# A change to a kernel

A Trainium2 kernel in raw Bass. Each change is traced through the code before it is run; then its result is given, and at the end why.

## The inputs

From the reference program:

~~~python
D_MODEL = 1024
BATCH = 1
SEQ = 1024
DEPTH = 1
CONV_WIDTH = D_MODEL // 2
RWKV_WIDTH = D_MODEL - CONV_WIDTH
RWKV_HEAD = 64
RWKV_HEADS = RWKV_WIDTH // RWKV_HEAD
CONV_K = 31
DECAY_LORA = 64
A_LORA = 64
GATE_LORA = 160
D_FF = 2816
FFN_CONV_K = 3
N_RWKV_IN = 3 * RWKV_WIDTH + DECAY_LORA + A_LORA + GATE_LORA
N_IN = 2 * CONV_WIDTH + N_RWKV_IN
RWKV_SPLITS = (RWKV_WIDTH, 2 * RWKV_WIDTH, 3 * RWKV_WIDTH,
               3 * RWKV_WIDTH + DECAY_LORA, 3 * RWKV_WIDTH + DECAY_LORA + A_LORA)
RMS_EPS = 1e-6
LN_EPS = 1e-5
LNX_EPS = 64e-5
DEPTH_2 = 2
HEAD_DIM = 64
ATTN_WIDTH = D_MODEL
N_Q_HEADS = ATTN_WIDTH // HEAD_DIM
N_KV_HEADS = N_Q_HEADS // 4
Q_PER_KV = N_Q_HEADS // N_KV_HEADS
KV_WIDTH = N_KV_HEADS * HEAD_DIM
WINDOW = 128
ATTN_BLOCK = 128
D_INNER = D_MODEL
SSM_HEAD_DIM = 64
N_SSM_HEADS = D_INNER // SSM_HEAD_DIM
N_SSM_GROUPS = 2
SSM_HEADS_PER_GROUP = N_SSM_HEADS // N_SSM_GROUPS
D_STATE = 128
CONV_WIDTH_2 = 4
CHUNK = 128
RMS_EPS_2 = 1e-5
def setup_inputs(seed=0):
    out = dict(first_inputs(seed))
    for name, value in second_inputs(seed + 1).items():
        if name != "x":
            out[name + "_2"] = value
    return out
def setup_inputs(seed=0):
    import zlib
    import numpy as np
    out = dict(_drawn_inputs(seed))
    spreads = {}
    factors = {'mix_post_g': 3.131,
     'conv_dw_b': 6.601,
     'conv_ln_g': 3.947,
     'conv_ln_b': 8.0,
     'w2': 4.409,
     'k_k': 4.347,
     'k_a': 3.777,
     'lnx_g': 5.781,
     'lnx_b': 8.0,
     'ffn_pre_g': 2.762,
     'ffn_post_g': 3.897,
     'ffn_dw_b': 6.919,
     'conv_b_2': 5.768,
     'd_skip_2': 2.752,
     'ssm_norm_w_2': 8.0,
     'sinks_2': 5.386}
    for name, (base, spread) in spreads.items():
        noise = np.random.default_rng([zlib.crc32(name.encode()), seed]).standard_normal(out[name].shape)
        drawn = base * np.exp(spread * noise) if base else spread * noise
        out[name] = __import__('jax').numpy.asarray(drawn.astype(out[name].dtype))
    for name, factor in factors.items():
        out[name] = (out[name] * factor).astype(out[name].dtype)
    return out
~~~

## The kernel

This version passes the check below. Parts that the changes do not touch are left out, as marked.

~~~python
from collections import namedtuple
from contextlib import ExitStack
import numpy as np
import concourse.bass as bass
from concourse import mybir
F32 = mybir.dt.float32
F32R = mybir.dt.float32r
ACT = mybir.ActivationFunctionType
ALU = mybir.AluOpType
AX = mybir.AxisListType.X
P = 128
T = 1024
D = 1024
TT = T // P
KT = D // P
# ... lines 16 to 20 left out
HD = 64
# ... lines 22 to 33 left out
DI = 1024
SH = DI // HD
SG = 2
# ... lines 37 to 68 left out
    block = (r // BLK) == (n // BLK)
# ... lines 70 to 85 left out
def alloc(m, ctx, name, shape, dtype=F32):
    m.tensors += 1
    return ctx.enter_context(m.nc.sbuf_tensor(f"{name}_sb{m.tensors}", shape, dtype))
# ... lines 89 to 92 left out
    def __init__(self, nc, t):
        self.nc, self.t = nc, t
        self.ctx = ExitStack()
        self.tensors = 0
        self.phases = 0
        self.used = []
# ... lines 99 to 101 left out
    m.PS = m.ctx.enter_context(nc.psum_tensor("PS", [P, 8, 512], F32))
    m.cols = sb("cols", [P, NCOLS])
# ... lines 104 to 106 left out
    m.small = sb("small", [P, 64])
    m.silu_c = sb("silu_c", [P, KT])
    m.HT = None
    m.col = lambda name, k=0, n=1: m.cols[:, COLS[name][0] + k:COLS[name][0] + k + n]
    m.const = lambda name: m.consts[:, CONSTS[name][0]:CONSTS[name][0] + CONSTS[name][1]]
    return m
class Chain:
    def __init__(self, eng, sem):
        self.eng, self.sem, self.n = eng, sem, 0
    def __call__(self, ins):
        self.n += 1
        ins.then_inc(self.sem, 1)
        self.eng.wait_ge(self.sem, self.n)
def phase(m, names):
    m.phases += 1
    handles = [m.nc.alloc_semaphore(f"{n}_{m.phases}") for n in names.split()]
    m.used += handles
    return namedtuple("Signals", names)(*handles)
# ... lines 125 to 130 left out
    def __init__(self, m, s, sub, slots, bank, row):
        self.m, self.s, self.sub, self.slots, self.bank, self.row = m, s, sub, slots, bank, row
        self.k_in = [s.k_in0, s.k_in1, s.k_in2, s.k_in3, s.k_in4, s.k_in5, s.k_in6, s.k_in7]
    def load(self, sp, k):
        at = 3 * D * self.sub
# ... lines 136 to 144 left out
    def move(self, act):
        act.wait_ge(self.s.rows, 1)
        self.m.nc.scalar.copy(self.row, self.m.PS[:, self.bank, :]).then_inc(self.s.rows_out, 1)
# ... lines 148 to 156 left out
        both = m.small[:, 32:32 + 2 * KT]
        turned = m.PS[:, self.bank, :].rearrange("p (c g a) -> p g c a", c=4, g=4)[:, :, :, 0]
# ... lines 159 to 166 left out
def bank2(m, b, rows=P):
    return m.PS[0:rows, 2 * b:2 * b + 2, :].rearrange("p a b -> p (a b)")
# ... lines 169 to 171 left out
    def __init__(self, m, src, norm, HH, HL, X, ev, ada_room=None):
        self.m, self.src, self.norm, self.HH, self.HL = m, src, norm, HH, HL
        self.X, self.ev = X, ev.rearrange("p (a b) -> p a b", a=2)
        self.s = s = phase(m, self.signals + (self.ada_signals if ada_room else ""))
        self.x_in = [s.in0, s.in1, s.in2, s.in3, s.in4, s.in5, s.in6, s.in7]
        self.ada = AdaRows(m, s, norm, ada_room[:-1], KT - 1, ada_room[-1]) if ada_room else None
        self.rstd, self.eps = m.small[:, TT:2 * TT], m.small[:, 2 * TT:2 * TT + 1]
        self.sums = m.small[:, 0:TT]
# ... lines 180 to 184 left out
    def sync(self, sp, first_weights=None):
# ... lines 186 to 276 left out
def half_product(m, pe, WH, WL, HH, HL, bank, half, ready=None):
# ... lines 278 to 285 left out
    nc, t, PS = m.nc, m.t, m.PS
# ... lines 287 to 294 left out
        block = ctx.enter_context(nc.Block())
# ... lines 296 to 303 left out
        rows = width
# ... lines 305 to 307 left out
        pair = lambda n: n % 4
# ... lines 309 to 421 left out
    nc, t, PS = m.nc, m.t, m.PS
    QW = 2 * P
    SLOTS = 3
    with ExitStack() as ctx:
        SQ = alloc(m, ctx, "squares", [P, 2, T])
# ... lines 427 to 438 left out
        block = ctx.enter_context(nc.Block())
        R = lambda q: RKQ[:, q]
        K = lambda q: RKQ[:, CT + q]
        Q = lambda q: RKQ[:, 2 * CT + q]
        eps = m.small[:, 0:1]
        both = m.small[:, 32:32 + 2 * KT]
        rows = lambda g: slice(32 * g, 32 * g + 32)
        part = lambda g: slice(QW * g, QW * (g + 1))
        pair = lambda n: PS[:, 2 * n:2 * n + 2, :].rearrange("p a b -> p (a b)")
        wide = lambda n: PS[:, 2 * n:2 * n + 2, :]
# ... lines 449 to 477 left out
            def spread(n, q, src, sem, count):
                pick = m.const("headpick")[:, q * P:(q + 1) * P]
                for a in range(2):
                    for b in range(2):
                        g = 2 * b + a
                        last = pe.matmul(PS[:, 2 * n + b, part(a)], pick[rows(g)], src[rows(g)], start=True, stop=True)
                    last.then_inc(sem, 1)
                    if a == 0:
                        pe.wait_ge(sem, count)
# ... lines 487 to 583 left out
            def square(q):
                if q >= 2:
                    act.wait_ge(s.ss, q - 1)
                nc.scalar.activation(SQ[:, q % 2], K(q), ACT.Square, scale=m.col("k_k", q)).then_inc(s.sq, 1)
# ... lines 588 to 591 left out
            def exps(q):
                act.wait_ge(s.scan, q + 1)
                act.wait_ge(s.kmod, min(q + 3, CT))
                if q >= 2:
                    act.wait_ge(s.ex_done, q - 1)
                nc.scalar.activation(EX[:, q % 2, 0], CS[:, q], ACT.Exp, scale=DECAY).then_inc(s.ex, 1)
                nc.scalar.activation(EX[:, q % 2, 1], CS[:, q], ACT.Exp, scale=-DECAY).then_inc(s.ex, 1)
# ... lines 599 to 642 left out
        def _(pool):
            pool.wait_ge(s.lnc, 1)
            for q in range(CT):
                nc.gpsimd.tensor_tensor(MIX[:, q], MIX[:, q], LB[:], ALU.subtract).then_inc(s.centred, 1)
# ... lines 647 to 721 left out
    nc, t, PS = m.nc, m.t, m.PS
# ... lines 723 to 731 left out
        S = alloc(m, ctx, "state", [P, 3, CT, HD])
        st = alloc(m, ctx, "stats", [P, 2, 4, RH])
# ... lines 734 to 742 left out
        block = ctx.enter_context(nc.Block())
        state = lambda k, c: S[:, (2 * k + c) % 3]
# ... lines 745 to 759 left out
        plan = []
# ... lines 761 to 778 left out
        plan = [step for _, step in sorted(plan, key=lambda step: round(step[0], 3))]
        count, filled, emptied, before, last_in, done = {"act": 0, "dve": 0}, {}, {}, {}, {}, 0
        for k, g, name, eng, banks in plan:
# ... lines 782 to 793 left out
        def empty(eng, key):
            who, n = emptied[key]
            eng.wait_ge(s.act if who == "act" else s.dve, n)
        every = [(f, par, 4 * par + f, 2 * f + par) for f in range(CT) for par in range(2)]
        half = lambda c: slice(c * CH, (c + 1) * CH)
# ... lines 799 to 801 left out
        def _(sp):
            sp.dma_start(LNX[:, 0], t.lnx_g.to_broadcast([P, CW])).then_inc(s.rows_in, 16)
            sp.dma_start(LNX[:, 1], t.lnx_b.to_broadcast([P, CW])).then_inc(s.rows_in, 16)
# ... lines 805 to 959 left out
            def square(k):
                empty(act, (k, k % 2, "Y"))
                nc.scalar.activation(Y2k(k), Yk(k), ACT.Square).then_inc(s.squared, 1)
            def root(k):
                act.wait_ge(s.varied, k + 1)
                nc.scalar.activation(st[:, k % 2, 1], st[:, k % 2, 1], ACT.Sqrt, scale=1.0 / HD, bias=m.small[:, 0:1]
                                     ).then_inc(s.rooted, 1)
# ... lines 967 to 1118 left out
    nc, t, PS = m.nc, m.t, m.PS
# ... lines 1120 to 1125 left out
        tmp = alloc(m, ctx, "scaled", [P, 2, D])
# ... lines 1127 to 1129 left out
        block = ctx.enter_context(nc.Block())
        ss, rstd, eps = m.small[:, 0:TT], m.small[:, TT:2 * TT], m.small[:, 2 * TT:2 * TT + 1]
        G = TT // 2
# ... lines 1133 to 1225 left out
    nc, t, PS = m.nc, m.t, m.PS
# ... lines 1227 to 1233 left out
        block = ctx.enter_context(nc.Block())
# ... lines 1235 to 1313 left out
def down_projection(m, MID, GM, src, dst, ahead):
    nc, t, PS = m.nc, m.t, m.PS
    SLOTS, LAST = 5, 4
    with ExitStack() as ctx:
# ... lines 1318 to 1323 left out
        X = MID[:, 0:TT]
# ... lines 1325 to 1327 left out
        block = ctx.enter_context(nc.Block())
        ss, base, rstd, eps = (m.small[:, 2 * i * TT:2 * (i + 1) * TT] for i in range(4))
        eps = eps[:, 0:1]
# ... lines 1331 to 1347 left out
        def _(pool):
            for i in range(len(steps)):
                pool.wait_ge(raw_in[i % 2], 16 * (i // 2 + 1))
                if i >= SLOTS:
                    pool.wait_ge(s.used, i - SLOTS + 1)
                nc.gpsimd.tensor_copy(WH[:, i % SLOTS], RAW[:, i % 2]).then_inc(s.whigh, 1)
                pool.wait_ge(s.whigh, i + 1)
                nc.gpsimd.tensor_tensor(WL[:, i % SLOTS], RAW[:, i % 2], WH[:, i % SLOTS], ALU.subtract
                                        ).then_inc(s.split, 1)
# ... lines 1357 to 1385 left out
        def _(act):
# ... lines 1387 to 1410 left out
            for k in range(TT):
# ... lines 1412 to 1416 left out
                nc.scalar.activation(rstd[:, k:k + 1], ss[:, TT + k:TT + k + 1], ACT.Sqrt, scale=1.0 / D,
                                     bias=base[:, k:k + 1]).then_inc(s.rooted, 1)
# ... lines 1419 to 1439 left out
class Ahead:
    def __init__(self, m, raw, layer, w, at):
        self.raw = raw
        self.src = w[:, at:at + P].rearrange("(k p) n -> p k n", p=P)
        self.ahead_in = m.nc.alloc_semaphore(f"ahead_in_{layer}")
    def load(self, sp):
        sp.dma_start(self.raw, self.src).then_inc(self.ahead_in, 16)
class TurnedIn:
    def __init__(self, m, HH, HL):
        self.m, self.HH, self.HL = m, HH, HL
        self.s = phase(m, "turned high low")
    def at(self, n):
        return slice(None), n % KT, slice(n // KT * NH, (n // KT + 1) * NH)
    def tensor(self, pe, half):
        m, s = self.m, self.s
        for n in range(half * KT, half * KT + KT):
# ... lines 1456 to 1461 left out
            last.then_inc(s.turned, 1)
    def ready(self, pe, half, k):
        pe.wait_ge(self.s.low, half * KT + k + 1)
    def scalar(self, act):
        for n in range(2 * KT):
            act.wait_ge(self.s.turned, n + 1)
            self.m.nc.scalar.copy(self.HH[self.at(n)], self.m.PS[:, n % 4, :]).then_inc(self.s.high, 1)
    def vector(self, dve):
        for n in range(2 * KT):
            dve.wait_ge(self.s.high, n + 1)
# ... lines 1472 to 1483 stand in the diff
        sp.dma_start(self.rows[:, 1], self.a_log.to_broadcast([P, SH])).then_inc(self.s.par_in, 16)
    def scalar_raw(self, act):
        s, nc = self.s, self.m.nc
        act.wait_ge(s.par_in, 32)
        nc.scalar.activation(self.rows[:, 1], self.rows[:, 1], ACT.Exp).then_inc(s.e, 1)
        act.wait_ge(s.ab, 1)
        nc.scalar.activation(self.tmp[:, 0], self.DT[:], ACT.Abs).then_inc(s.e, 1)
        act.wait_ge(s.e, 2)
        nc.scalar.activation(self.tmp[:, 1], self.tmp[:, 0], ACT.Exp, scale=-1.0).then_inc(s.e, 1)
    def scalar_sums(self, act):
        s, nc = self.s, self.m.nc
        act.wait_ge(s.sums, 1)
        nc.scalar.activation(self.EI[:], self.sums, ACT.Exp).then_inc(s.ex, 1)
        nc.scalar.mul(self.NA[:], self.sums, -1.0).then_inc(s.acs, 1)
    def scalar_ends(self, act):
        s, nc = self.s, self.m.nc
        act.wait_ge(s.last, 1)
# ... lines 1501 to 1506 stand in the diff
        ax, e, sv, z, poly = (self.tmp[:, i] for i in range(5))
        by_head = lambda ap: ap.rearrange("p (c h) -> p c h", h=SH)
        every = lambda row: row.unsqueeze(1).to_broadcast([P, TT, SH])
        dve.wait_ge(s.par_in, 32)
        v.tensor_tensor(by_head(self.DT[:]), by_head(self.DT[:]), every(self.rows[:, 0]), ALU.add).then_inc(s.ab, 1)
        dve.wait_ge(s.e, 3)
        do(v.tensor_scalar(sv, e, 2.0, None, ALU.add))
        do(v.reciprocal(sv, sv))
        do(v.tensor_tensor(sv, sv, e, ALU.mult))
        do(v.tensor_tensor(z, sv, sv, ALU.mult))
# ... lines 1517 to 1521 left out
        do(v.scalar_tensor_tensor(out=self.DT[:], in0=self.DT[:], scalar=0.0, in1=poly, op0=ALU.max, op1=ALU.add))
        do(v.scalar_tensor_tensor(out=by_head(self.DA[:]), in0=by_head(self.DT[:]), scalar=-1.0,
                                  in1=every(self.rows[:, 1]), op0=ALU.mult, op1=ALU.mult))
        dve.wait_ge(s.acs, 1)
        dve.wait_ge(s.last, 1)
        dve.wait_ge(s.ex, 2)
        v.tensor_tensor(self.DE[:], self.ends, self.NA[:], ALU.add).then_inc(s.ex, 1)
    def tensor_sums(self, pe):
        pe.wait_ge(self.s.chain, 5 + 2 * 7 + 3)
        pe.matmul(self.sums, self.m.const("tri"), self.DA[:], start=True, stop=True).then_inc(self.s.sums, 1)
# ... lines 1532 to 1537 stand in the diff
    with ExitStack() as ctx:
        KH = alloc(m, ctx, "k", [P, 4, T])
        V = alloc(m, ctx, "v", [P, TT, KVW])
# ... lines 1541 to 1543 left out
        ST = alloc(m, ctx, "staged", [P, 2, T])
# ... lines 1545 to 1556 left out
        block = ctx.enter_context(nc.Block())
# ... lines 1558 to 1573 left out
        before = {job: sum(o[0] in ("xbc", "zs") for o in staged[:j] if slot[o] == slot[job])
# ... lines 1575 to 1582 left out
        pair = lambda n: 2 + n % 2
# ... lines 1584 to 1604 left out
        def _(pe):
            def half_tile(n, half):
# ... lines 1607 to 1610 left out
                bank = 2 * pair(n) + half
                cols = slice(half * NH, (half + 1) * NH)
                for k in range(KT):
                    if n == 0:
                        x.ready(pe, half, k)
                    for a, b in ((WH, HH), (WH, HL), (WL, HH)):
                        last = pe.matmul(PS[:, bank, :], a[:, n % 2, k], b[:, k, cols],
                                         start=k == 0 and a is WH and b is HH, stop=k == KT - 1 and a is WL)
                if half:
                    last.then_inc(s.tile, 1)
            def scores(u):
                g, nb = units[u]
# ... lines 1623 to 1629 stand in the diff
                    at, b = (i // 2) * 2 * P, HD * (i % 2)
                    last = pe.matmul(PS[:, 2 * (u % 2) + i % 2, at + lo(nb):at + 2 * P],
                                     QT[b:b + HD, 2 * (g % 2) + i // 2, nb * P:(nb + 1) * P],
# ... lines 1633 to 1635 left out
            def turn(u):
                g, nb = units[u]
                pe.wait_ge(s.probs, u + 1)
                for a in range(2):
                    if a == 0 and nb == 0:
                        pe.sem_inc(s.turned, 1)
# ... lines 1642 to 1718 left out
        def _(act):
# ... lines 1720 to 1727 left out
            def evacuate(n):
# ... lines 1729 to 1755 left out
                else:
                    ch = layer * XT + i
                    nc.scalar.activation(st, src, ACT.Identity, bias=m.col("conv_b_2", ch),
                                         scale=m.col("conv_w_2", ch * CK2 + CK2 - 1)).then_inc(s.tap, 1)
# ... lines 1760 to 1767 left out
            def exps(u):
                g, nb = units[u]
                act.wait_ge(s.neg, u + 1)
                nc.scalar.activation(ES[:, u % 2], ES[:, u % 2], ACT.Exp).then_inc(s.exps, 1)
                for i in range(G4):
                    p = SC[:, u % 2, i, lo(nb):2 * P]
                    nc.scalar.activation(p, p, ACT.Exp, bias=NM[:, u % 2, i:i + 1],
                                         accum_out=DN[:, u % 2, i:i + 1]).then_inc(s.exps, 1)
# ... lines 1776 to 1798 left out
            for u in range(N + 1):
                if u:
                    move0(u - 1)
                if u < N:
                    exps(u)
                evacuate(F + u - 1)
                if u:
                    finish(F + u - 2)
                if u > 1 and u % TT == 1:
# ... lines 1808 to 1813 stand in the diff
        def _(dve):
            do = Chain(dve, s.chain)
            v = nc.vector
            def bias(u):
# ... lines 1818 to 1821 left out
                if u >= 2:
                    dve.wait_ge(s.turned, 2 * (u - 1))
                for i in range(G4):
                    h, at = G4 * g + i, (i // 2) * 2 * P
                    ins = v.tensor_tensor_reduce(
# ... lines 1827 to 1838 left out
            def inverse(u):
# ... lines 1840 to 1842 left out
            def taps(n):
                kind, i = jobs[n]
# ... lines 1845 to 1847 left out
                ch, st = layer * XT + i, ST[:, slot[kind, i]]
                for tap in range(1, CK2):
                    ins = v.scalar_tensor_tensor(out=st[:, tap:T], in0=bank2(m, pair(n))[:, 0:T - tap],
# ... lines 1851 to 1855 left out
            def gate(u):
                g, nb = units[u]
                dve.wait_ge(s.outed, u + 1)
                if nb == 0:
                    free(dve, where["za", 2 * g + 1])
                a = AT[:, 2 * (g % 2):2 * (g % 2) + 2, nb * P:(nb + 1) * P]
                v.tensor_tensor(a, PS[:, 2 * (u % 2), 0:2 * P].rearrange("p (i q) -> p i q", i=2), a, ALU.mult
                                ).then_inc(s.gated, 1)
            x.vector(dve)
            dve.wait_ge(s.small_free, 2)
            step.vector(dve)
            dve.wait_ge(s.sink_in, 16)
            for u in range(N + 1):
                if u < N:
                    bias(u)
                if u:
                    move1(u - 1)
                if u < N:
                    inverse(u)
# ... lines 1875 to 2079 stand in the diff
    Q = 2 * KT
    SLOTS, BACK, LAST = 4, 8, 5
    with ExitStack() as ctx:
# ... lines 2083 to 2086 left out
        WH = alloc(m, ctx, "w_high", [P, SLOTS, NH], F32R)
        WL = alloc(m, ctx, "w_low", [P, SLOTS, NH], F32R)
# ... lines 2089 to 2092 left out
        block = ctx.enter_context(nc.Block())
        sums = m.small[:, 0:2 * TT].rearrange("p (a b) -> p a b", a=2)
        minus_mean, rstd, squares, eps = (m.small[:, i * TT:(i + 1) * TT] for i in range(2, 6))
        eps = eps[:, 0:1]
        X = HT
        tiles = list(range(KT, Q)) + list(range(KT))
# ... lines 2099 to 2209 left out
            def normalise(k):
                dve.wait_ge(s.root, k + 1)
                v.reciprocal(rstd[:, k:k + 1], rstd[:, k:k + 1]).then_inc(s.inverse, 1)
                v.scalar_tensor_tensor(out=X[:, k], in0=X[:, k], scalar=minus_mean[:, k:k + 1], in1=LN[:, 0],
                                       op0=ALU.add, op1=ALU.mult).then_inc(s.chain, 1)
                dve.wait_ge(s.inverse, k + 1)
                dve.wait_ge(s.chain, k + 1)
                v.scalar_tensor_tensor(out=X[:, k], in0=X[:, k], scalar=rstd[:, k:k + 1], in1=LN[:, 1],
                                       op0=ALU.mult, op1=ALU.add).then_inc(s.out, 1)
# ... lines 2219 to 2228 left out
def first_block(m, gate, x_mid, dst, ahead):
    nc, t = m.nc, m.t
    with ExitStack() as whole:
        GM = [gate, on_the_right(m, whole, "gate", [P, D])[:]]
        with ExitStack() as mixing:
            MIX = alloc(m, mixing, "mix", [P, CT, T])
            V = alloc(m, mixing, "values", [P, CT, T])
            with ExitStack() as operands:
# ... lines 2237 to 2239 left out
                RKQ = alloc(m, operands, "rkq", [P, 3 * CT, T])
                with ExitStack() as parts:
                    HH = alloc(m, parts, "h_high", [P, KT, T], F32R)
                    with ExitStack() as early:
                        ADA = alloc(m, early, "ada_rows", [P, KT, T])
                    HL = alloc(m, parts, "h_low", [P, KT, T], F32R)
# ... lines 2246 to 2257 left out
            tiles = [V[:, q] for q in range(CT)] + [MIX[:, q] for q in range(CT)]
            out_projection(m, tiles, t.w_out, GM[0], alloc(m, mixing, "x_tokens", [P, TT, D]), x_mid)
        recycle(m)
        with ExitStack() as ctx:
            MID = alloc(m, ctx, "mid", [P, FT, T])
            with ExitStack() as parts:
                HH, HL = (alloc(m, parts, n, [P, KT, T], F32R) for n in ("h_high", "h_low"))
                up_projection(m, MID, HH, HL, NormedIn(m, x_mid, 1, HH, HL, MID[:, 0:TT], MID[:, TT]))
            down_projection(m, MID, GM[1], x_mid, dst, ahead)
def second_layer(m, i, src, dst, primed, after):
    t = m.t
# ... lines 2269 to 2283 stand in the diff
    between = lambda name: nc.dram_tensor(name, (T, D), F32, kind="Internal").ap()
    x_mid, x1, x2 = between("after_mixing"), between("after_first_block"), between("after_first_layer")
    shared = on_the_right(m, m.ctx, "gate_or_weights", [P, D])[:]
    weights = [Ahead(m, shared.rearrange("p (k n) -> p k n", k=KT), i, t.w_in_2[i], O_K) for i in range(LAYERS)]
    first_block(m, shared, x_mid, x1, weights[0])
    m.HT = alloc(m, m.ctx, "HT_2", [P, KT, T])
# ... lines 2290 to 2327 left out
def kernel(**inputs):
# ... lines 2329 to 2334 left out
    tensors = {
        n: nc.dram_tensor(n, a.shape, _mybir.dt.from_np(a.dtype), kind="ExternalInput").ap()
# ... lines 2337 to 2343 left out
~~~

## The check

Each version is built for the chip and then run in the instruction-level simulator with its race detector on. The run must end, and the outputs must be finite and agree with the reference within bounds. A version can fail by a data race, a semaphore race, a deadlock, NaN or inf, wrong values, a read of memory that it has not written, or a refusal by the build. The simulator fills memory that was never written with NaN and refuses most reads of bytes that still belong to an earlier tile. The race detector takes semaphore waits and drains, with what follows from them, as order. Queue order serves between TensorE's matmuls and transposes, except in the row-tile case below; on another engine it does not order a compute instruction's write after an earlier compute instruction's read, whatever the distance. It also counts as data races, when nothing orders them, two engines on one PSUM bank and 32-partition quadrant, reads included; two matmuls from different row tiles of one tiling mode into one bank and quadrant; and two Pool instructions in which different Q7 cores both read or both write the same 16 partitions, the cores being counted from each operand's start partition. A wait on an engine's compute instruction covers its earlier compute instructions. Most reads of SBUF or PSUM bytes last written under another tensor's name are refused, padding included.

## Change 1, to the kernel above

~~~diff
--- before.py
+++ after.py
@@ -1472,12 +1472,12 @@
             self.m.nc.vector.tensor_tensor(self.HL[self.at(n)], self.m.PS[:, n % 4, :], self.HH[self.at(n)],
                                            ALU.subtract).then_inc(self.s.low, 1)
 class StepSizes:
-    def __init__(self, m, ctx, dt_bias, a_log, DT, NA, EI, DE, CD, DA):
-        self.m, self.dt_bias, self.a_log = m, dt_bias, a_log
+    def __init__(self, m, ctx, dt_bias, a_log, DT, NA, EI, DE, CD, DA, rows_d):
+        self.m, self.dt_bias, self.a_log, self.rows_d = m, dt_bias, a_log, rows_d
         self.DT, self.NA, self.EI, self.DE, self.CD, self.DA = DT, NA, EI, DE, CD, DA
         self.rows = alloc(m, ctx, "dt_rows", [P, 2, SH])
         self.tmp = alloc(m, ctx, "dt_tmp", [P, 5, TT * SH])
-        self.s = phase(m, "par_in ab e chain sums acs last ex")
+        self.s = phase(m, "par_in ab e chain sums acs last ex turned row_out")
         self.sums, self.ends = m.PS[:, 0, 0:TT * SH], m.PS[:, 2, 0:TT * SH]
     def sync(self, sp):
         sp.dma_start(self.rows[:, 0], self.dt_bias.to_broadcast([P, SH])).then_inc(self.s.par_in, 16)
@@ -1501,6 +1501,10 @@
         nc.scalar.activation(self.CD[:], self.ends, ACT.Exp).then_inc(s.ex, 1)
         act.wait_ge(s.ex, 3)
         nc.scalar.activation(self.DE[:], self.DE[:], ACT.Exp)
+        act.wait_ge(s.turned, 1)
+        nc.scalar.copy(self.tmp[:, 0], self.m.PS[:, 3, 0:TT * SH]).then_inc(s.ex, 1)
+        act.wait_ge(s.ex, 4)
+        act.dma_start(self.rows_d, self.tmp[:, 0]).then_inc(s.row_out, 16)
     def vector(self, dve):
         s, v = self.s, self.m.nc.vector
         do = Chain(dve, s.chain)
@@ -1532,6 +1536,7 @@
     def tensor_ends(self, pe):
         pe.wait_ge(self.s.acs, 1)
         pe.matmul(self.ends, self.m.const("minus_last"), self.NA[:], start=True, stop=True).then_inc(self.s.last, 1)
+        pe.transpose(self.m.PS[:, 3, 0:TT * SH], self.NA[:], self.m.const("ident")).then_inc(self.s.turned, 1)
 def projections_and_attention(m, layer, w, sinks, HH, HL, x, step, attn_d, xbc_d, gate_d, primed):
     nc, t, PS = m.nc, m.t, m.PS
     G4 = 4
@@ -1623,7 +1628,7 @@
                 if u >= 2:
                     pe.wait_ge(s.gated, u - 1)
                 if u == 1:
-                    pe.wait_ge(step.s.ex, 3)
+                    pe.wait_ge(step.s.ex, 4)
                 if nb == 0:
                     free(pe, where["q", 2 * g + 1])
                 for i in range(G4):
@@ -1808,6 +1813,7 @@
                     store_attention(u // TT - 1)
             store_attention(KVH - 1)
             act.wait_ge(s.stored, 16 * KVH)
+            act.wait_ge(step.s.row_out, 16)
             act.wait_ge(stage[0], 16 * sum(slot[j] == 0 for j in staged if j[0] in ("xbc", "zs")))
             act.wait_ge(stage[1], 16 * sum(slot[j] == 1 for j in staged if j[0] in ("xbc", "zs")))
         @block.vector
@@ -1875,205 +1881,273 @@
                 if u:
                     taps(F + u - 1)
                     gate(u - 1)
-def state_space(m, d_skip, xbc_d, gate_d, DT, DA, NA, EI, DE, CD):
+def state_space(m, d_skip, xbc_d, gate_d, rows_d, DT, NA, EI, DE, CD):
     nc, t, PS, HT = m.nc, m.t, m.PS, m.HT
-    BF16 = mybir.dt.bfloat16
     GW = DI // SG
+    SLOTS = 3
     with ExitStack() as ctx:
         SQ = alloc(m, ctx, "gated_squares", [P, KT, P])
-        RS = alloc(m, ctx, "inverse_rms", [P, 2, SG, P])
+        RS = alloc(m, ctx, "inverse_rms", [P, 2, HD])
         XB = alloc(m, ctx, "xbc", [P, XT, T])
         ZS = alloc(m, ctx, "z_gate", [P, KT, T])
-        E = alloc(m, ctx, "decays", [P, SH, P])
-        XS = alloc(m, ctx, "x_by_token", [P, DI])
-        XDT = alloc(m, ctx, "x_dt", [P, DI])
-        XDE = alloc(m, ctx, "x_dt_decayed", [P, DI])
+        E = alloc(m, ctx, "decays", [P, SLOTS, SH, P])
+        XDT = alloc(m, ctx, "x_dt", [P, 2, DI])
+        XDE = alloc(m, ctx, "x_dt_decayed", [P, 2, DI])
         Y = alloc(m, ctx, "y", [P, 2, DI])
-        tmp = alloc(m, ctx, "y_tmp", [P, DI])
-        BC = alloc(m, ctx, "b_and_cb", [P, 512])
-        S = alloc(m, ctx, "state", [P, DI])
-        DS = alloc(m, ctx, "skip_rows", [P, SH])
+        BC = alloc(m, ctx, "b_and_cb", [P, 2, 512])
+        S = alloc(m, ctx, "state", [P, 2, DI])
+        SKIP = alloc(m, ctx, "skip_diagonal", [P, KT, P])
+        skip = alloc(m, ctx, "skip_rows", [P, SH])
         eps = m.small[:, 0:1]
-        identb = ctx.enter_context(nc.sbuf_tensor(f"ident_bf16_{m.phases}", [P, P], BF16))
-        negb = ctx.enter_context(nc.sbuf_tensor(f"neg_bf16_{m.phases}", [P, 4, P], BF16))
-        s = phase(m, "rows_in x_in0 x_in1 z_in pe act dve pool masks m_ready chain y_sum squared inverse normed")
+        s = phase(m, "skip_in row_in0 row_in1 row_in2 x_in0 x_in1 z_in b x yo st yd g ss spread kept cb moved small xdt xde "
+                     "yo_out st_out y gate grown exps masked squared rooted inverse normed")
+        row_in = [s.row_in0, s.row_in1, s.row_in2]
         block = ctx.enter_context(nc.Block())
-        order = [("B", "act", 7, 1), ("R0", "act", 4, 1), ("X", "act", 0, 2), ("R1", "act", 5, 1),
-                 ("R2", "act", 4, 1), ("R3", "act", 5, 1), ("G", "dve", 0, 2),
-                 ("YO", "dve", 2, 2), ("ST", "dve", 6, 2), ("SS", "act", 4, 1), ("YD", "dve", 0, 2)]
-        plan = [(c - (name in ("G", "SS")), name, eng, bank, n) for c in range(TT) for name, eng, bank, n in order
-                if name not in ("G", "SS") or c]
-        plan += [(TT - 1, "G", "dve", 0, 2), (TT - 1, "SS", "act", 4, 1)]
-        count, filled, emptied, before, last_in = {"act": 0, "dve": 0}, {}, {}, {}, {}
-        for i, (c, name, eng, bank, n) in enumerate(plan):
-            count[eng] += 1
-            filled[c, name], emptied[c, name] = i + 1, (eng, count[eng])
-            before[c, name] = sorted({last_in[b] for b in range(bank, bank + n) if b in last_in})
-            for b in range(bank, bank + n):
-                last_in[b] = (c, name)
-        def empty(eng, key):
-            who, n = emptied[key]
-            eng.wait_ge(s.act if who == "act" else s.dve, n)
         by_head = lambda ap: ap.rearrange("p (h c) -> p h c", h=SH)
         wide = lambda ap, c: ap[:, c * SH:(c + 1) * SH].unsqueeze(2).to_broadcast([P, SH, HD])
+        cols = lambda c: slice(c * P, (c + 1) * P)
+        X_ST, YO_YD, G_RS = (slice(b, b + 2) for b in (0, 2, 6))
+        heads = lambda pair: PS[:, pair, :].rearrange("p a (h c) -> p (a h) c", c=HD)
+        tiles = lambda pair: PS[:, pair, :].rearrange("p a (b c) -> p (a b) c", b=4)
         @block.sync
         def _(sp):
-            sp.dma_start(DS[:], d_skip.to_broadcast([P, SH])).then_inc(s.rows_in, 16)
-            for cols, sem in ((slice(0, P), s.x_in0), (slice(P, T), s.x_in1)):
-                sp.dma_start(XB[:, :, cols], xbc_d[:, :, cols].rearrange("k p t -> p k t")).then_inc(sem, 16)
+            def rows(c):
+                sp.dma_start(E[:, c % SLOTS], rows_d[c * SH:(c + 1) * SH].unsqueeze(0).to_broadcast([P, SH, P])
+                             ).then_inc(row_in[c % SLOTS], 16)
+            rows(0)
+            sp.dma_start(XB[:, :, 0:P], xbc_d[:, :, 0:P].rearrange("k p t -> p k t")).then_inc(s.x_in0, 16)
+            sp.dma_start(skip[:], d_skip.to_broadcast([P, SH])).then_inc(s.skip_in, 16)
+            rows(1)
+            sp.dma_start(XB[:, :, P:T], xbc_d[:, :, P:T].rearrange("k p t -> p k t")).then_inc(s.x_in1, 16)
+            rows(2)
             sp.dma_start(ZS[:], gate_d.rearrange("k p t -> p k t")).then_inc(s.z_in, 16)
+            for c in range(SLOTS, TT):
+                sp.wait_ge(s.yd, c - SLOTS + 1)
+                rows(c)
         @block.tensor
         def _(pe):
-            pe.wait_ge(s.masks, 3)
+            def b_and_cb(c):
+                if c:
+                    pe.wait_ge(s.moved, c)
+                    pe.wait_ge(s.cb, c)
+                for g in range(SG):
+                    pe.transpose(PS[:, 4, g * P:(g + 1) * P], XB[:, KT + g, cols(c)], m.const("ident"))
+                for g in range(SG):
+                    last = pe.matmul(PS[:, 4, (2 + g) * P:(3 + g) * P], XB[:, KT + g, cols(c)],
+                                     XB[:, KT + SG + g, cols(c)], start=True, stop=True)
+                last.then_inc(s.b, 1)
+            def x_turned(c):
+                if c:
+                    pe.wait_ge(s.st_out, c)
+                for q in range(KT):
+                    last = pe.transpose(PS[:, q // 4, (q % 4) * P:(q % 4 + 1) * P], XB[:, q, cols(c)], m.const("ident"))
+                last.then_inc(s.x, 1)
+            def from_state(c):
+                pe.wait_ge(s.st_out, c)
+                pe.wait_ge(s.y, c)
+                for g in range(SG):
+                    last = pe.matmul(PS[:, 2 + g, :], XB[:, KT + SG + g, cols(c)], S[:, c % 2, g * GW:(g + 1) * GW],
+                                     start=True, stop=True)
+                last.then_inc(s.yo, 1)
+            def to_state(c):
+                pe.wait_ge(s.moved, c + 1)
+                pe.wait_ge(s.xde, c + 1)
+                for g in range(SG):
+                    last = pe.matmul(PS[:, g, :], BC[:, c % 2, g * P:(g + 1) * P], XDE[:, c % 2, g * GW:(g + 1) * GW],
+                                     start=True, stop=True)
+                last.then_inc(s.st, 1)
+            def within(c):
+                pe.wait_ge(s.xdt, c + 1)
+                if c:
+                    pe.wait_ge(s.yo_out, c)
+                else:
+                    pe.wait_ge(s.small, 2)
+                for q in range(KT):
+                    pe.matmul(PS[:, 2 + q // 4, (q % 4) * P:(q % 4 + 1) * P], XB[:, q, cols(c)], SKIP[:, q],
+                              start=q % 4 == 0, stop=False, skip_group_check=True)
+                for h in range(SH):
+                    if h % 8 == 0:
+                        pe.wait_ge(s.masked, 2 * c + h // 8 + 1)
+                    last = pe.matmul(PS[:, 2 + h // 8, (h % 8) * HD:(h % 8 + 1) * HD], E[:, c % SLOTS, h],
+                                     XDT[:, c % 2, h * HD:(h + 1) * HD], start=False, stop=True, skip_group_check=True)
+                last.then_inc(s.yd, 1)
+            def y_turned(c):
+                pe.wait_ge(s.y, c + 1)
+                if c:
+                    pe.wait_ge(s.normed, c)
+                for q in range(KT):
+                    last = pe.transpose(PS[:, 6 + q // 4, (q % 4) * P:(q % 4 + 1) * P],
+                                        Y[:, c % 2, q * P:(q + 1) * P], m.const("ident"))
+                last.then_inc(s.g, 1)
+            def square_sums(c):
+                pe.wait_ge(s.squared, c + 1)
+                if c:
+                    pe.wait_ge(s.rooted, c)
+                for q in range(KT // SG):
+                    for r in range(4):
+                        g, a = r // 2, r % 2
+                        last = pe.matmul(PS[32 * r:32 * r + 32, 5, 0:HD], m.const("ones")[:, 0:32],
+                                         SQ[:, g * (KT // SG) + q, a * HD:(a + 1) * HD], start=q == 0,
+                                         stop=q == KT // SG - 1)
+                last.then_inc(s.ss, 1)
+            def spread(c):
+                pe.wait_ge(s.inverse, c + 1)
+                for a in range(2):
+                    for g in range(SG):
+                        r = slice(32 * (2 * g + a), 32 * (2 * g + a) + 32)
+                        last = pe.matmul(PS[:, 6 + g, a * HD:(a + 1) * HD], m.const("headpick")[r, 0:P], RS[r, c % 2],
+                                         start=True, stop=True)
+                    last.then_inc(s.spread, 1)
+                    if a == 0:
+                        pe.wait_ge(s.spread, 2 * c + 1)
             pe.wait_ge(s.x_in0, 16)
-            for c, name, eng, bank, n in plan:
-                if (c, name) == (1, "B"):
-                    pe.wait_ge(s.x_in1, 16)
-                for key in before[c, name]:
-                    empty(pe, key)
-                B = PS[:, bank, :]
-                cols = slice(c * P, (c + 1) * P)
-                if name == "X":
-                    for q in range(KT):
-                        last = pe.transpose(PS[:, bank + q // 4, (q % 4) * P:(q % 4 + 1) * P], XB[:, q, cols],
-                                            m.const("ident"))
-                elif name == "B":
-                    for g in range(SG):
-                        pe.transpose(B[:, g * P:(g + 1) * P], XB[:, KT + g, cols], m.const("ident"))
-                    for g in range(SG):
-                        last = pe.matmul(B[:, (2 + g) * P:(3 + g) * P], XB[:, KT + g, cols],
-                                         XB[:, KT + SG + g, cols], start=True, stop=True)
-                elif name[0] == "R":
-                    r = int(name[1])
-                    pe.matmul(B, identb[:], negb[:].rearrange("p a b -> p (a b)"), start=True, stop=False,
-                              skip_group_check=True)
-                    for i in range(4):
-                        at = c * SH + 4 * r + i
-                        last = pe.matmul(B[:, i * P:(i + 1) * P], DA[:, at:at + 1].to_broadcast([P, P]),
-                                         m.const("tri"), start=False, stop=i == 3, skip_group_check=True)
-                elif name == "G":
-                    pe.wait_ge(s.y_sum, c + 1)
-                    for q in range(KT):
-                        last = pe.transpose(PS[:, bank + q // 4, (q % 4) * P:(q % 4 + 1) * P],
-                                            Y[:, c % 2, q * P:(q + 1) * P], m.const("ident"))
-                elif name == "SS":
-                    pe.wait_ge(s.squared, c + 1)
-                    for g in range(SG):
-                        for q in range(KT // SG):
-                            last = pe.matmul(B[:, g * P:(g + 1) * P], m.const("ones"), SQ[:, g * (KT // SG) + q],
-                                             start=q == 0, stop=q == KT // SG - 1)
-                elif name == "YO":
-                    if c:
-                        empty(pe, (c - 1, "ST"))
-                    for g in range(SG):
-                        last = pe.matmul(PS[:, bank + g, :], XB[:, KT + SG + g, cols], S[:, g * GW:(g + 1) * GW],
-                                         start=True, stop=True)
-                elif name == "ST":
-                    empty(pe, (c, "B"))
-                    pe.wait_ge(s.pool, 3 * c + 3)
-                    for g in range(SG):
-                        last = pe.matmul(PS[:, bank + g, :], BC[:, g * P:(g + 1) * P], XDE[:, g * GW:(g + 1) * GW],
-                                         start=True, stop=True)
-                elif name == "YD":
-                    pe.wait_ge(s.m_ready, 4 * c + 4)
-                    for h in range(SH):
-                        last = pe.matmul(PS[:, bank + h // 8, (h % 8) * HD:(h % 8 + 1) * HD], E[:, h],
-                                         XDT[:, h * HD:(h + 1) * HD], start=True, stop=True)
-                last.then_inc(s.pe, 1)
+            b_and_cb(0)
+            x_turned(0)
+            for c in range(TT):
+                if c >= 2:
+                    spread(c - 2)
+                if c:
+                    from_state(c)
+                if c < TT - 1:
+                    to_state(c)
+                if c:
+                    y_turned(c - 1)
+                within(c)
+                if c + 1 < TT:
+                    if c == 0:
+                        pe.wait_ge(s.x_in1, 16)
+                    b_and_cb(c + 1)
+                    x_turned(c + 1)
+                if c:
+                    square_sums(c - 1)
+            spread(TT - 2)
+            y_turned(TT - 1)
+            square_sums(TT - 1)
+            spread(TT - 1)
         @block.scalar
         def _(act):
-            def squares(c):
-                empty(act, (c, "G"))
+            def move(c):
+                act.wait_ge(s.b, c + 1)
+                if c >= 2:
+                    act.wait_ge(s.st, c - 1)
+                nc.scalar.copy(BC[:, c % 2, 0:2 * P], PS[:, 4, 0:2 * P]).then_inc(s.moved, 1)
+            def exps(c):
+                e = E[:, c % SLOTS]
+                act.wait_ge(row_in[c % SLOTS], 16 * (c // SLOTS + 1))
+                for h in range(SH):
+                    at = c * SH + h
+                    last = nc.scalar.activation(e[:, h], e[:, h], ACT.Exp, bias=NA[:, at:at + 1], scale=-1.0)
+                last.then_inc(s.exps, 1)
+            def square(c):
+                act.wait_ge(s.gate, c + 1)
                 if c:
-                    act.wait_ge(s.pe, filled[c - 1, "SS"])
-                nc.scalar.activation(SQ[:], HT[:, :, c * P:(c + 1) * P], ACT.Square).then_inc(s.squared, 1)
-            for c, name, eng, bank, n in plan:
-                if eng != "act":
-                    continue
-                if name == "SS":
-                    squares(c)
-                act.wait_ge(s.pe, filled[c, name])
-                B = PS[:, bank, :]
-                both = bank2(m, bank // 2)
-                if name == "X":
-                    if c:
-                        act.wait_ge(s.pool, 3 * c)
-                    ins = nc.scalar.copy(XS[:], both)
-                elif name == "B":
-                    ins = nc.scalar.copy(BC[:], B)
-                elif name[0] == "R":
-                    for i in range(4):
-                        h = 4 * int(name[1]) + i
-                        ins = nc.scalar.activation(E[:, h], B[:, i * P:(i + 1) * P], ACT.Exp,
-                                                   bias=NA[:, c * SH + h:c * SH + h + 1])
-                elif name == "SS":
-                    if c >= 2:
-                        act.wait_ge(s.normed, c - 1)
-                    ins = nc.scalar.activation(RS[:, c % 2], B[:, 0:SG * P].rearrange("p (g n) -> p g n", g=SG),
-                                               ACT.Sqrt, scale=1.0 / GW, bias=eps)
-                ins.then_inc(s.act, 1)
-        @block.gpsimd
-        def _(pool):
-            pool.wait_ge(s.rows_in, 16)
-            v = nc.gpsimd
+                    act.wait_ge(s.ss, c)
+                nc.scalar.activation(SQ[:], HT[:, :, cols(c)], ACT.Square).then_inc(s.squared, 1)
+            def root(c):
+                act.wait_ge(s.ss, c + 1)
+                if c >= 2:
+                    act.wait_ge(s.spread, 2 * c - 2)
+                nc.scalar.activation(RS[:, c % 2], PS[:, 5, 0:HD], ACT.Sqrt, scale=1.0 / GW, bias=eps).then_inc(s.rooted, 1)
+            exps(0)
+            move(0)
+            act.wait_ge(s.small, 2)
             for c in range(TT):
-                empty(pool, (c, "X"))
                 if c:
-                    pool.wait_ge(s.pe, filled[c - 1, "YD"])
-                v.tensor_tensor(by_head(XDT[:]), by_head(XS[:]), wide(DT, c), ALU.mult).then_inc(s.pool, 1)
-                if c >= 2:
-                    pool.wait_ge(s.pe, filled[c - 2, "G"])
-                v.tensor_tensor(by_head(Y[:, c % 2]), by_head(XS[:]), DS[:].unsqueeze(2).to_broadcast([P, SH, HD]),
-                                ALU.mult).then_inc(s.pool, 1)
-                pool.wait_ge(s.pool, 3 * c + 1)
-                v.tensor_tensor(by_head(XDE[:]), by_head(XDT[:]), wide(DE, c), ALU.mult).then_inc(s.pool, 1)
+                    square(c - 1)
+                if c + 1 < TT:
+                    exps(c + 1)
+                    move(c + 1)
+                if c:
+                    root(c - 1)
+            square(TT - 1)
+            root(TT - 1)
         @block.vector
         def _(dve):
             v = nc.vector
-            do = Chain(dve, s.chain)
-            v.tensor_copy(identb[:], m.const("ident")).then_inc(s.masks, 1)
-            v.tensor_copy(negb[:], m.const("neg_up").unsqueeze(1).to_broadcast([P, 4, P])).then_inc(s.masks, 1)
+            def masked(c):
+                dve.wait_ge(s.b, c + 1)
+                if c >= 2:
+                    dve.wait_ge(s.masked, 2 * c - 2)
+                v.tensor_tensor(BC[:, c % 2, 2 * P:4 * P].rearrange("p (g n) -> p g n", g=SG),
+                                PS[:, 4, 2 * P:4 * P].rearrange("p (g n) -> p g n", g=SG),
+                                m.const("tri").unsqueeze(1).to_broadcast([P, SG, P]), ALU.mult).then_inc(s.cb, 1)
+            def weigh(c):
+                dve.wait_ge(s.exps, c + 1)
+                dve.wait_ge(s.cb, c + 1)
+                for g in range(SG):
+                    e = E[:, c % SLOTS, 8 * g:8 * g + 8]
+                    cb = BC[:, c % 2, (2 + g) * P:(3 + g) * P].unsqueeze(1).to_broadcast([P, SH // SG, P])
+                    v.scalar_tensor_tensor(out=e, in0=e, scalar=1.0, in1=cb, op0=ALU.min, op1=ALU.mult
+                                           ).then_inc(s.masked, 1)
+            def inputs(c):
+                dve.wait_ge(s.x, c + 1)
+                if c >= 2:
+                    dve.wait_ge(s.yd, c - 1)
+                v.tensor_tensor(by_head(XDT[:, c % 2]), heads(X_ST), wide(DT, c), ALU.mult).then_inc(s.xdt, 1)
+                v.tensor_tensor(by_head(XDE[:, c % 2]), heads(X_ST), wide(DE, c), ALU.mult).then_inc(s.xde, 1)
+            def gate(c):
+                dve.wait_ge(s.g, c + 1)
+                if c == 0:
+                    dve.wait_ge(s.z_in, 16)
+                v.tensor_tensor(HT[:, :, cols(c)], tiles(G_RS), ZS[:, :, cols(c)], ALU.mult).then_inc(s.gate, 1)
+            def invert(c):
+                dve.wait_ge(s.rooted, c + 1)
+                v.reciprocal(RS[:, c % 2], RS[:, c % 2]).then_inc(s.inverse, 1)
+            def normalise(c):
+                dve.wait_ge(s.spread, 2 * c + 2)
+                h = HT[:, :, cols(c)].rearrange("p (g k) n -> p g k n", g=SG)
+                v.tensor_tensor(h, h, PS[:, G_RS, 0:P].unsqueeze(2).to_broadcast([P, SG, KT // SG, P]), ALU.mult
+                                ).then_inc(s.normed, 1)
             v.memset(eps, RMS_EPS_2)
-            v.memset(S[:], 0.0).then_inc(s.masks, 1)
-            dve.wait_ge(s.rows_in, 16)
-            def gate(c):
-                dve.wait_ge(s.z_in, 16)
-                dve.wait_ge(s.pe, filled[c, "G"])
-                v.tensor_tensor(HT[:, :, c * P:(c + 1) * P],
-                                PS[:, 0:2, :].rearrange("p a (b c) -> p (a b) c", b=4),
-                                ZS[:, :, c * P:(c + 1) * P], ALU.mult).then_inc(s.dve, 1)
-            def normalise(c):
-                empty(dve, (c, "SS"))
-                v.reciprocal(RS[:, c % 2], RS[:, c % 2]).then_inc(s.inverse, 1)
-                dve.wait_ge(s.inverse, c + 1)
-                h = HT[:, :, c * P:(c + 1) * P].rearrange("p (g k) n -> p g k n", g=SG)
-                v.tensor_tensor(h, h, RS[:, c % 2].unsqueeze(2).to_broadcast([P, SG, KT // SG, P]), ALU.mult
-                                ).then_inc(s.normed, 1)
+            v.tensor_tensor(DE[:], DE[:], DT[:], ALU.mult).then_inc(s.kept, 1)
+            dve.wait_ge(s.skip_in, 16)
+            for a in range(2):
+                half = slice(a * HD, (a + 1) * HD)
+                v.tensor_tensor(SKIP[half], m.const("ident")[half].unsqueeze(1).to_broadcast([HD, KT, P]),
+                                skip[half].rearrange("p (q a) -> p a q", a=2)[:, a].unsqueeze(2).to_broadcast([HD, KT, P]),
+                                ALU.mult).then_inc(s.small, 1)
+            masked(0)
+            dve.wait_ge(s.kept, 1)
+            inputs(0)
+            weigh(0)
             for c in range(TT):
-                for r in range(4):
-                    empty(dve, (c, "B"))
-                    empty(dve, (c, f"R{r}"))
-                    cb = BC[:, (2 + r // 2) * P:(3 + r // 2) * P].unsqueeze(1).to_broadcast([P, 4, P])
-                    v.tensor_tensor(E[:, 4 * r:4 * r + 4], E[:, 4 * r:4 * r + 4], cb, ALU.mult).then_inc(s.m_ready, 1)
+                y = Y[:, c % 2]
+                if c:
+                    dve.wait_ge(s.yo, c)
+                    if c >= 2:
+                        dve.wait_ge(s.g, c - 1)
+                    v.tensor_tensor(by_head(y), heads(YO_YD), wide(EI, c), ALU.mult).then_inc(s.yo_out, 1)
+                    if c < TT - 1:
+                        v.tensor_tensor(by_head(S[:, (c + 1) % 2]), by_head(S[:, c % 2]), wide(CD, c), ALU.mult
+                                        ).then_inc(s.grown, 1)
+                if c >= 2:
+                    normalise(c - 2)
+                if c < TT - 1:
+                    dve.wait_ge(s.st, c + 1)
+                    after = S[:, (c + 1) % 2]
+                    if c:
+                        dve.wait_ge(s.grown, c)
+                        v.tensor_tensor(after, after, PS[:, X_ST, :].rearrange("p a b -> p (a b)"), ALU.add
+                                        ).then_inc(s.st_out, 1)
+                    else:
+                        v.tensor_copy(after, PS[:, X_ST, :].rearrange("p a b -> p (a b)")).then_inc(s.st_out, 1)
                 if c:
                     gate(c - 1)
-                pair = lambda b: PS[:, b:b + 2, :].rearrange("p a (h c) -> p (a h) c", c=HD)
-                y = by_head(Y[:, c % 2])
-                dve.wait_ge(s.pe, filled[c, "YO"])
-                v.tensor_tensor(by_head(tmp[:]), pair(2), wide(EI, c), ALU.mult).then_inc(s.dve, 1)
-                do(v.tensor_tensor(by_head(S[:]), by_head(S[:]), wide(CD, c), ALU.mult))
-                dve.wait_ge(s.dve, emptied[c, "YO"][1])
-                dve.wait_ge(s.pool, 3 * c + 2)
-                do(v.tensor_tensor(Y[:, c % 2], Y[:, c % 2], tmp[:], ALU.add))
-                dve.wait_ge(s.pe, filled[c, "ST"])
-                v.tensor_tensor(S[:], S[:], PS[:, 6:8, :].rearrange("p a b -> p (a b)"), ALU.add).then_inc(s.dve, 1)
-                dve.wait_ge(s.pe, filled[c, "YD"])
-                v.tensor_tensor(y, y, pair(0), ALU.add).then_inc(s.dve, 1)
-                dve.wait_ge(s.dve, emptied[c, "YD"][1])
-                v.sem_inc(s.y_sum, 1)
+                dve.wait_ge(s.yd, c + 1)
                 if c:
-                    normalise(c - 1)
+                    dve.wait_ge(s.yo_out, c)
+                    v.tensor_tensor(by_head(y), by_head(y), heads(YO_YD), ALU.add).then_inc(s.y, 1)
+                else:
+                    v.tensor_copy(by_head(y), heads(YO_YD)).then_inc(s.y, 1)
+                if c + 1 < TT:
+                    masked(c + 1)
+                    inputs(c + 1)
+                    weigh(c + 1)
+                if c:
+                    invert(c - 1)
+            normalise(TT - 2)
             gate(TT - 1)
+            invert(TT - 1)
             normalise(TT - 1)
 def mix_and_norm(m, layer, w, ln_g, ln_b, attn_d, src, dst, ahead):
     nc, t, PS, HT = m.nc, m.t, m.PS, m.HT
@@ -2269,15 +2343,16 @@
     row = lambda ap: ap[i:i + 1]
     scratch = lambda name, tiles: m.nc.dram_tensor(f"{name}_{i}", (tiles, P, T), F32, kind="Internal").ap()
     attn_d, xbc_d, gate_d = scratch("attn", KT), scratch("xbc", XT), scratch("gate", KT)
+    rows_d = m.nc.dram_tensor(f"running_sums_{i}", (TT * SH, P), F32, kind="Internal").ap()
     with ExitStack() as whole:
         DT, DA, NA, EI, DE, CD = (alloc(m, whole, n, [P, TT * SH]) for n in ("dt", "dta", "na", "ei", "de", "cd"))
         with ExitStack() as ctx:
             HH, HL = (alloc(m, ctx, n, [P, KT, T], F32R) for n in ("x_high", "x_low"))
             x = TurnedIn(m, HH, HL)
-            step = StepSizes(m, ctx, row(t.dt_bias_2), row(t.a_log_2), DT, NA, EI, DE, CD, DA)
+            step = StepSizes(m, ctx, row(t.dt_bias_2), row(t.a_log_2), DT, NA, EI, DE, CD, DA, rows_d)
             projections_and_attention(m, i, t.w_in_2[i], row(t.sinks_2), HH, HL, x, step, attn_d, xbc_d, gate_d,
                                       primed)
-        state_space(m, row(t.d_skip_2), xbc_d, gate_d, DT, DA, NA, EI, DE, CD)
+        state_space(m, row(t.d_skip_2), xbc_d, gate_d, rows_d, DT, NA, EI, DE, CD)
     mix_and_norm(m, i, t.w_out_2[i], row(t.ln_g_2), row(t.ln_b_2), attn_d, src, dst, after)
 def hybrid_kernel(nc, t):
     m = make(nc, t)
~~~

### Trace

1. The diff, in order:
   - `StepSizes` gains `rows_d` and the signals `turned`, `row_out`.
   - `scalar_ends` gains a copy from PSUM bank 3 to `tmp[:, 0]` and a DMA to `rows_d`.
   - `tensor_ends` gains a transpose of `NA` into bank 3.
   - `scores(1)` waits for `ex` 4 instead of 3; ACT waits for `row_out` at the end.
   - `state_space` is rewritten: E in three slots, double `XDT`, `XDE`, `BC` and `S`, a `SKIP` diagonal, new bank use (0-1 X/ST, 2-3 YO/YD, 4 B and CB, 5 square sums, 6-7 G/RS), and no Pool block.
   - `second_layer` creates `running_sums_{i}` with shape (128, 128).

2. Bank 3 in the projection phase. `TurnedIn` uses banks `n % 4`, with DVE's subtract as last reader. The new transpose follows `acs`, which follows `sums`, which follows DVE's chain count 22. `x.vector(dve)` stands earlier on DVE, so its bank-3 reads are covered. Projections use banks 4-7. Scores for u=1 use banks 2 and 3. The `ex` increments are EI (1), CD (2), DVE's DE (3) and the copy (4), so `wait_ge(step.s.ex, 4)` covers the new reader.

3. `tmp[:, 0]` is overwritten. Could DVE still read `ax`? The printed wait on chain 22 precedes `sums`, then `acs`, then `turned`, and DVE's reads of `tmp` belong to that chain. ACT waits for `ex` 4 before its DMA, and for `row_out` 16 before the block ends. The DMA's source and destination are both [128, 128]. Row `c*16+h` holds minus the running sum by token, which is what `rows(c)` reads back.

4. Space and shapes. New tensors per partition: 4 + 0.5 + 48 + 32 + 24 + 8 + 8 + 8 + 4 + 8 + 4 KiB, about 148.6 KiB; the old set was about 125 KiB. With `HT` 32, the shared 4 and the step sizes 3, this is about 188 KiB before constants and columns, whose sizes are left out. No evidence of overflow is printed.

5. E slots. `rows(0..2)` fill three slots. `rows(3)` waits for `yd` 1, the end of `within(0)`, which itself waited for `masked` 2. ACT waits for `row_in[c % 3]` at `16*(c//3+1)`: c=0 gives 16, c=3 gives 32, c=7 gives slot 1 at 48. Each slot has its own semaphore, so increments do not mix.

6. Values. `exp(-row + NA)` is exp(cs[l] - cs[s]). For l < s it may exceed 1 and even overflow; `op0=ALU.min` with 1.0 bounds it, and `cb`, masked by `tri`, is 0 there. The result is 0, though whether an intermediate inf occurs depends on drawn data. `SKIP` uses head 2q+a on partition half a, matching channel q*128+p. In `within`, `start` at q=0 and q=4 clears the bits of banks 2 and 3; q=1..3 overwrite and then the heads accumulate where the bits are set, as the Trainium skill's PSUM page states for zero regions.

7. Row tiles. `square_sums` uses K=128 and four output quadrants, so the groups have separate bits. `spread` for a=0 uses rows 0 and 64 into banks 6 and 7, for a=1 rows 32 and 96 into the same banks. Different row tiles meet in bank 6, but `pe.wait_ge(s.spread, 2 * c + 1)` stands between them: 1 at c=0, 15 at c=7. That closes it.

8. State and outputs. `from_state(1)` waits for `st_out` 1 and `y` 1. DVE's write of S[0] at c=1 waits for `yo` 1. `to_state(c)` writes banks 0-1 after `xde` c+1, and `x_turned(7)` waits for `st_out` 7, given at c=6. DVE's write into `Y[:, 0]` at c=2 waits for `g` 1. `XDE[:, 0]` at c=2 waits for `yd` 1, which stands after `to_state(0)` on PE. These close.

9. Cycles. PE at c=2 needs `inverse` 1 for `spread(0)`, which DVE gives at the end of its c=1 trip after ACT's `root(0)`. ACT's `move(2)` before it needs `b` 3, issued by PE in trip 1 before `square_sums(0)`. `exps(2)` needs only `rows(2)`. No cycle appears. The last trip issues no `to_state(7)`, and nobody waits for `st` 8.

10. Bank 4 has two readers. After `last.then_inc(s.b, 1)`, ACT runs `nc.scalar.copy(BC[:, c % 2, 0:2 * P], PS[:, 4, 0:2 * P])`, and DVE's `masked` reads `PS[:, 4, 2 * P:4 * P]`. The old code had one reader, ACT copying the whole bank. Question: does a wait keep the two new reads apart? At c=0 ACT waits for `row_in0` and `b` 1, then reads. DVE waits for `skip_in` 16 and `b` 1, then reads. ACT's `small` wait stands after `move(0)`, so it does not order that read. DVE does not wait for `moved`; ACT does not wait for `cb`. PE waits for both before refilling the bank, but that does not order the two reads.

11. Can a roundabout order exist in later trips? At c=1 DVE comes to `masked(1)` after `yd` 1, which by way of `to_state(0)` implies only `moved` 1, the previous copy. ACT's `move(1)` follows `exps(1)` and `square(0)`; `square(0)` waits for `gate` 1, which DVE gives in trip 1, ahead of `masked(2)`, not after `masked(1)`. But trip c=0 of ACT has no `square`, so `move(1)` has no such wait at all. At c=7, `move(7)` waits for `st` 6 and stands after `gate` 6, given in DVE's trip 6 before `masked(7)`. Neither side is ordered after the other's read of the same fill.

12. Disjoint columns do not help. The PSUM page of the Trainium skill says ScalarE and VectorE reads of one bank and quadrant collide even at disjoint columns. Both reads span all 128 partitions of bank 4, so all four quadrants are shared. The check counts this as a data race.

13. Weighing: the ACT/DVE pair on bank 4 is unordered from the first chunk, on every schedule. The overflow of step 6 is data-dependent and bounded before use. The forecast is a PSUM bank conflict between `move(0)` and `masked(0)`.

Verdict before the run: it fails with a data race (chance of passing: 4 in 100).

### Result

The version produced NaN or inf.

~~~text
NonfiniteError: dt.float32@decays_sb94_set+640:[[6144, 128], [1, 128]]_acted has 3953 nonfinite elements, 24.127197265625%
~~~

## Trying a fix

The message names `decays` at offset 640 with row pitch 6144 = 3*16*128. At 128 columns per head that is slot 0, head 5, so the output of `exps(0)` for `h` 5 holds 3953 nonfinite values of 16384. The activation forms exp(cs[l] - cs[s]). For l < s the running sum falls from l to s, the exponent is positive, and beyond about 88.7 fp32 gives inf. Step 6 saw this but trusted `op0=ALU.min`, which acts only after the write. The changed `exps` dropped the old `negb` mask that stood before the exp. The exponent must be bounded at 0 first: max(row[l], NA[s]) in E does so in one instruction and leaves l >= s alone. Separately, the unordered bank 4 reads of step 10 need a wait.

~~~diff
--- before.py
+++ after.py
@@ -1901,5 +1901,5 @@
         eps = m.small[:, 0:1]
         s = phase(m, "skip_in row_in0 row_in1 row_in2 x_in0 x_in1 z_in b x yo st yd g ss spread kept cb moved small xdt xde "
-                     "yo_out st_out y gate grown exps masked squared rooted inverse normed")
+                     "yo_out st_out y gate grown bounded exps masked squared rooted inverse normed")
         row_in = [s.row_in0, s.row_in1, s.row_in2]
         block = ctx.enter_context(nc.Block())
@@ -2034,5 +2034,5 @@
             def exps(c):
                 e = E[:, c % SLOTS]
-                act.wait_ge(row_in[c % SLOTS], 16 * (c // SLOTS + 1))
+                act.wait_ge(s.bounded, c + 1)
                 for h in range(SH):
                     at = c * SH + h
@@ -2065,6 +2065,11 @@
         def _(dve):
             v = nc.vector
+            def bound(c):
+                dve.wait_ge(row_in[c % SLOTS], 16 * (c // SLOTS + 1))
+                e = E[:, c % SLOTS]
+                own = NA[:, c * SH:(c + 1) * SH].unsqueeze(2).to_broadcast([P, SH, P])
+                v.tensor_tensor(e, e, own, ALU.max).then_inc(s.bounded, 1)
             def masked(c):
-                dve.wait_ge(s.b, c + 1)
+                dve.wait_ge(s.moved, c + 1)
                 if c >= 2:
                     dve.wait_ge(s.masked, 2 * c - 2)
@@ -2107,4 +2112,6 @@
                                 skip[half].rearrange("p (q a) -> p a q", a=2)[:, a].unsqueeze(2).to_broadcast([HD, KT, P]),
                                 ALU.mult).then_inc(s.small, 1)
+            bound(0)
+            bound(1)
             masked(0)
             dve.wait_ge(s.kept, 1)
@@ -2134,4 +2141,6 @@
                 if c:
                     gate(c - 1)
+                if c + 2 < TT:
+                    bound(c + 2)
                 dve.wait_ge(s.yd, c + 1)
                 if c:
~~~

Every exponent is now at most 0, so E stays within 0 to 1. `bound(c + 2)` needs `yd` c, already given in the previous trip, and precedes ACT's `exps(c + 2)`, so no cycle forms. `masked` waits for `moved`, which orders the two bank 4 reads. ACT reaches that `move` on gates already issued. No space is added, only one semaphore. The remaining risk is a race or a value error in the rewritten phase that the early stop hid. Chance of passing: 84 in 100.

The patched version passed the check.

The run confirms that bounding the exponent before `ACT.Exp` and ordering the bank 4 reads together pass; the patched version was not run on a chip. The patch cures the fault for the check. No run tested the wait on `s.moved` alone. The patch adds one DVE instruction per chunk, and `masked(c)` now comes after `exps(c)`, since `move(c)` stands behind it on ACT. `op0=ALU.min` in `weigh` is now redundant.

## Why change 1 failed

The deciding rule is the check's: as the message shows for an activation, its output must be finite where it is written, even if a later instruction bounds it. Before the change, `negb` was added in PSUM ahead of `ACT.Exp`, which kept the masked side from overflowing.

A chip (not run) would likely be unharmed by this fault: a minimum with 1.0 leaves 1, times a masked 0.

On a chip. Only the checker objects to this; by the code and the pages no harm to the result on a chip follows (not run).

The trace in hindsight. Step 6 had the cause: "may exceed 1 and even overflow". It left this to the drawn data, and step 13 closed it as "bounded before use", though the check rejects inf on the way. The removed code was the clue: a mask built from `neg_up` stood before the exponential, while the new code's two guards, `ALU.min` and the `tri` product, both stand after it. The draws of `dt_bias` and `a_log` are not printed, but an unbounded exponent was visible.

Steps 10 to 12 found two reads of bank 4, by ScalarE and VectorE, with no order between them, which the check counts as a data race. No run reported it, and the patched version orders the two. Step 11 errs in two details on the way. `move(1)` does not follow `square(0)`, as the step itself then notes. DVE gives `gate` 1 in trip 1, which is after `masked(1)` in trip 0, not before it. Since `move(1)` stands in ACT's trip 0 and does not wait for that gate, the two reads stay unordered all the same. Step 13 ranked it first without comparing positions: `exps(0)` precedes `move(0)` on ACT, so an overflow in chunk 0 ends the run before ACT's read of the bank. The message does not name the chunk; chunk 0 is likely.

To carry over. When a change removes a mask added before an exponential and bounds or masks the result afterwards, work out the sign and range of the exponent on the masked side, since this check refuses inf at the exponential's own output. Rank that against a race by where the exponential stands on its engine: if it comes ahead of that engine's own access of the racing pair, as `exps(0)` comes ahead of `move(0)`, it ends the run before the race.
